# A change to a kernel

A Trainium2 kernel in raw Bass. Each change is traced through the code before it is run; then its result is given, and at the end why.

## The inputs

From the reference program:

~~~python
D_MODEL = 1024
BATCH = 1
SEQ = 256
DEPTH = 2
A_HEAD_DIM = 64
A_Q_HEADS = 8
A_KV_HEADS = 2
WINDOW = 128
ROPE_THETA = 10000.0
B_HEADS = 4
B_HEAD_DIM = 128
B_CONV = 4
B_CHUNK = 64
LRU_WIDTH = D_MODEL
LRU_BLOCKS = 4
LRU_CONV = 4
LRU_C = 8.0
D_FF = 4 * D_MODEL
A_Q_W = A_Q_HEADS * A_HEAD_DIM
A_KV_W = A_KV_HEADS * A_HEAD_DIM
B_W = B_HEADS * B_HEAD_DIM
HYB_SPLITS = (A_Q_W, A_KV_W, A_KV_W, 3 * B_W, B_W, B_HEADS, B_HEADS)
HYB_PROJ = A_Q_W + 2 * A_KV_W + 4 * B_W + 2 * B_HEADS
MIX_W = A_Q_W + B_W
N_HYB = (DEPTH + 1) // 2
N_REC = DEPTH // 2
DN_ALPHA = (2 * DEPTH) ** 0.25
DN_BETA = (8 * DEPTH) ** -0.25
LN_EPS = 1e-5
NORM_EPS = 1e-6
GRID_W = 64
CTX_LEN = 256
D_FF_2 = 4 * D_MODEL
N_MOD = 6
MLA_HEADS = 8
QK_NOPE = 64
QK_ROPE = 32
QK_DIM = QK_NOPE + QK_ROPE
V_DIM = 64
MLA_WIDTH = MLA_HEADS * V_DIM
Q_LORA = 256
KV_LORA = 128
AXIS_DIM = QK_ROPE // 2
Q_BLOCK = 128
SM_SCALE = 1.0 / math.sqrt(QK_DIM)
CONF_WIDTH = 256
CONF_K = 31
SC_WIDTH = 256
SC_K = 3
def setup_inputs(seed=0):
    out = dict(first_inputs(seed))
    for name, value in second_inputs(seed + 1).items():
        if name != "x":
            out[name + "_2"] = value
    return out
def setup_inputs(seed=0):
    import zlib
    import numpy as np
    out = dict(_drawn_inputs(seed))
    spreads = {}
    factors = {'hyb_sinks': 8.0,
     'hyb_a_log': 3.805,
     'hyb_norm_w': 8.0,
     'rec_conv_b': 3.165,
     'rec_b_a': 8.0,
     'rec_b_x': 8.0,
     'g_post_mix_2': 2.843,
     'g_post_mlp_2': 2.924,
     'g_q_2': 8.0,
     'g_kv_2': 3.548,
     'conf_dw_b_2': 7.486,
     'conf_ln_g_2': 4.164,
     'conf_ln_b_2': 8.0,
     'g_branch_2': 2.721}
    for name, (base, spread) in spreads.items():
        noise = np.random.default_rng([zlib.crc32(name.encode()), seed]).standard_normal(out[name].shape)
        drawn = base * np.exp(spread * noise) if base else spread * noise
        out[name] = __import__('jax').numpy.asarray(drawn.astype(out[name].dtype))
    for name, factor in factors.items():
        out[name] = (out[name] * factor).astype(out[name].dtype)
    return out
~~~

## The kernel

This version passes the check below. Parts that the changes do not touch are left out, as marked.

~~~python
import math
import numpy as np
import concourse.bass as bass
from concourse import mybir
F32 = mybir.dt.float32
F32R = mybir.dt.float32r
ALU = mybir.AluOpType
ACT = mybir.ActivationFunctionType
AX = mybir.AxisListType
P = 128
D = 1024
KT = D // P
SEQ = 256
CTX = 256
TB = SEQ + CTX
D_FF = 4096
DEPTH = 2
QUARTERS = D_FF // D
# ... lines 19 to 21 left out
A_DH = 64
# ... lines 23 to 28 left out
QK = 96
NOPE = 64
# ... lines 31 to 34 left out
N_MOD = 6
RAW_SLOTS = 8
SPLIT_SLOTS = 4
LEAD = SPLIT_SLOTS - 1
FIRST = 2
BANKS = 4
HYB_IN = 22
GATES = 4
L2_IN = 14
MLP_UNITS = 2 * KT * QUARTERS
MOD_UNITS = DEPTH * N_MOD * KT
_CHAIN = [("v_tok", 2), ("gram", 2), ("qk", 1), ("AT", 2)]
_CHAIN += [(f"{part}{level}", 1 if part == "MT" else 2) for level in range(1, 7) for part in ("MT", "TMT")]
# ... lines 48 to 69 stand in the diff
    ("ln1_g", 2 * KT), ("ln1_b", 2 * KT), ("ln2_g", 2 * KT), ("ln2_b", 2 * KT),
    ("cond", 2 * KT), ("b_mod", DEPTH * N_MOD * KT),
    ("g_pre_mix", 2 * KT), ("g_post_mix", 2 * KT), ("g_pre_mlp", 2 * KT), ("g_post_mlp", 2 * KT),
# ... lines 73 to 75 left out
PCOL, _at = {}, 0
for _name, _width in _PARAM_WIDTHS:
# ... lines 78 to 84 stand in the diff
    for name, width in widths:
        out[name] = at
        at += width
    return out, at
SCOL, N_SHARED = _columns(_SHARED)
HCOL, N_HYB = _columns(_HYB)
def program(nc, xT_in, ctxT_in, weights, params_in, shared_in, hyb_in, out):
    psum = nc.alloc_psum_tensor("psum", [P, 8, 512], F32)
    MODBANK = 7
    raw_ring = nc.alloc_sbuf_tensor("raw_ring", [P, RAW_SLOTS, D], F32)
    hi_ring = nc.alloc_sbuf_tensor("hi_ring", [P, SPLIT_SLOTS, D], F32R)
    lo_ring = nc.alloc_sbuf_tensor("lo_ring", [P, SPLIT_SLOTS, D], F32R)
# ... lines 97 to 101 left out
    shared = nc.alloc_sbuf_tensor("shared", [P, N_SHARED], F32)
    ones = nc.alloc_sbuf_tensor("ones", [P, P], F32)
    eps = nc.alloc_sbuf_tensor("eps", [P, 2], F32)
    stat = nc.alloc_sbuf_tensor("stat", [P, TB], F32)
# ... lines 106 to 115 stand in the diff
    nc.alloc_sbuf_tensor("soft_place", [P, 4, 32], F32)
    Y0 = (nc.sbuf_base + 63) // 64 * 64
# ... lines 118 to 123 left out
        def __call__(self, name, shape, dtype=F32):
# ... lines 125 to 180 left out
    def pcol(name, i=0, n=1):
        return par[:, PCOL[name] + i:PCOL[name] + i + n]
    def hc(name, n=P, i=0):
        return h_const[:, HCOL[name] + i:HCOL[name] + i + n]
    def sc(name, n=P):
        return shared[:, SCOL[name]:SCOL[name] + n]
    ident = sc("ident")
    def bc(ap, n):
        return ap.unsqueeze(1).broadcast_to([P, n, ap.shape[1]])
    def bank(b, n=512):
        return psum[:, b, 0:n]
    def cells(b, n, w):
        return psum[:, b:b + (n * w + 511) // 512, :].rearrange("p b c -> p (b c)")[:, 0:n * w].rearrange("p (n w) -> p n w", w=w)
# ... lines 194 to 201 stand in the diff
    pe_step, act_step, dve_step = sem("pe_step"), sem("act_step"), sem("dve_step")
    flags = {}
    def flag(name):
        if name not in flags:
            flags[name] = sem(name)
        return flags[name]
    class Link:
        def __init__(self, engine, step):
            self.engine, self.step, self.count = engine, step, 0
        def __call__(self, instruction):
            instruction.then_inc(self.step, 1)
            self.count += 1
            self.engine.wait_ge(self.step, self.count)
# ... lines 215 to 217 left out
            nc.scalar.preload_act_table_set("natural_log_exp_and_others")
            now["exp"] = True
# ... lines 220 to 233 stand in the diff
        pe.wait_ge(lo_ready, n + 1)
        if u >= BANKS:
            pe.wait_ge(drained[u % BANKS], turn)
        s = u % SPLIT_SLOTS
        for k in range(KT):
            if first:
                first(k)
            w_hi, w_lo = hi_ring[:, s, k * P:(k + 1) * P], lo_ring[:, s, k * P:(k + 1) * P]
# ... lines 242 to 244 left out
        last.then_inc(unit_done, 1)
    def first_units(pe, u, hi, lo, T, first, n=None, turn=lambda u: u // BANKS):
        n = u if n is None else n
        pe.wait_ge(lo_ready, n + FIRST)
        for v in range(u, u + FIRST):
            pe.wait_ge(drained[v % BANKS], turn(v))
        for k in range(KT):
            first(k)
            for v in range(u, u + FIRST):
                s = v % SPLIT_SLOTS
                w_hi, w_lo = hi_ring[:, s, k * P:(k + 1) * P], lo_ring[:, s, k * P:(k + 1) * P]
# ... lines 256 to 258 left out
                if k == KT - 1:
                    last.then_inc(unit_done, 1)
    def wait_unit(engine, u, n=None):
# ... lines 262 to 311 stand in the diff
    def row2(i):
        return h_small[:, i, :].rearrange("p (t h) -> p t h", t=2)
# ... lines 314 to 319 left out
    def hyb_pe(pe):
# ... lines 321 to 324 left out
                last = nc.tensor.matmul(psum[:, 4, 8 * t:8 * t + 8], x[:, k, t * P:(t + 1) * P], pcol("tail", 8 * k, 8),
                                        start=(k == 0), stop=(k == KT - 1))
        last.then_inc(flag("logits"), 1)
        for u in range(HYB_IN):
            unit(pe, u, x_hi, x_lo, SEQ, first=(lambda k: pe.wait_ge(x_ready, k + 1)) if u == 0 else None)
# ... lines 330 to 354 left out
        for t in range(2):
            last = nc.tensor.transpose(cells(0, 2, P)[:, t, :], h_vT[:, t * P:(t + 1) * P], ident)
        last.then_inc(flag("v_rows"), 1)
        pe.wait_ge(flag("conv_silu"), 12)
# ... lines 359 to 365 stand in the diff
        for p in range(PAIRS):
            last = nc.tensor.transpose(cells(3, PAIRS, P)[:, p, :], pair_cols(k_h, p), ident)
# ... lines 368 to 472 left out
        for u in range(U_HOUT, U_HOUT + KT):
            unit(pe, u, x_hi, x_lo, SEQ, first=(lambda k: pe.wait_ge(flag("merged"), 2)) if u == U_HOUT else None)
    def hyb_act(act, link):
# ... lines 476 to 484 stand in the diff
        exp_set()
        nc.scalar.activation(row(EXP_A, 0, 4), pcol("a_log", 0, 4), ACT.Exp).then_inc(flag("exp_abs"), 1)
        def silu(i):
            act.wait_ge(flag("conv_done"), i + 1)
            other_set()
            nc.scalar.activation(h_conv[:, i, :], h_conv[:, i, :], ACT.Silu).then_inc(flag("conv_silu"), 1)
# ... lines 491 to 567 left out
        for f in range(2):
# ... lines 569 to 578 left out
            nc.scalar.activation(h_pT[:, :, :].rearrange("p t c -> p (t c)").rearrange("p (j c) -> p j c", c=P), cells(2, 12, P),
                                 ACT.Copy).then_inc(flag("a_pT_ready"), 1)
        act.wait_ge(flag("o_gated"), 1)
        nc.scalar.activation(x_hi[:, 4:8, 0:SEQ], h_o, ACT.Copy).then_inc(flag("merged_hi"), 1)
        act.wait_ge(flag("a_out_ps"), 2)
        nc.scalar.activation(x_hi[:, 0:4, 0:SEQ], cells(5, 4, SEQ), ACT.Copy).then_inc(flag("merged_hi"), 1)
# ... lines 585 to 590 stand in the diff
        lo_split(dve, 0)
        for k in range(KT):
            dve.wait_ge(split_hi, k + 1)
            nc.vector.tensor_tensor(x_lo[:, k, 0:SEQ], x[:, k, 0:SEQ], x_hi[:, k, 0:SEQ].bitcast(F32), ALU.subtract).then_inc(x_ready, 1)
# ... lines 595 to 602 stand in the diff
        nc.vector.scalar_tensor_tensor(row(ABS), row(A_IN), -1.0, row(A_IN), ALU.mult, ALU.min).then_inc(flag("abs_a"), 1)
        def conv(i):
# ... lines 605 to 690 left out
        for part in range(2):
# ... lines 692 to 740 left out
        nc.vector.tensor_tensor(x_lo[:, 4:8, 0:SEQ], h_o, x_hi[:, 4:8, 0:SEQ].bitcast(F32), ALU.subtract).then_inc(flag("merged"), 1)
        dve.wait_ge(flag("merged_hi"), 2)
# ... lines 743 to 748 stand in the diff
            nc.vector.scalar_tensor_tensor(y[:, k, 0:SEQ], x[:, k, 0:SEQ], ALPHA, bank(u % BANKS, SEQ), ALU.mult,
                                           ALU.add).then_inc(drained[u % BANKS], 1)
            next_lo(dve, u)
# ... lines 752 to 760 left out
    def norm_pe(pe, n, T, mean=None):
        if mean:
            for k in range(KT):
                wait_drained(pe, mean[1] + k)
# ... lines 765 to 769 left out
            last = nc.tensor.matmul(bank(5, T), ones[:, :], sq[:, k, 0:T], start=(k == 0), stop=(k == KT - 1))
# ... lines 771 to 802 stand in the diff
            last = nc.vector.tensor_scalar(x[:, k, 0:T], normed[:, k % 2, 0:T], pcol(g, ln // 2 * KT + k), pcol(b, ln // 2 * KT + k),
                                           ALU.mult, ALU.add)
            if s is None:
                last.then_inc(flag("x_updated"), 1)
            else:
# ... lines 808 to 819 stand in the diff
        dve.wait_ge(flag("norm_rstd"), n + 1)
# ... lines 821 to 837 left out
    def mlp_pe(pe, m, base, T, s):
        with pe.Fori(0, QUARTERS) as i:
            turn = lambda u: i * 4 + u // BANKS
            first_units(pe, base, x_hi, x_lo, T, lambda k: pe.wait_ge(x_ready, KT * (s + 1) + k + 1), i * 16 + base, turn)
            for u in range(base + FIRST, base + KT):
                unit(pe, u, x_hi, x_lo, T, n=i * 16 + u, turn=turn(u))
            for j in range(KT):
                u = base + KT + j
                unit(pe, u, hid_hi, hid_lo, T,
                     first=(lambda k: pe.wait_ge(flag("hidden_ready"), i * KT + (KT * QUARTERS * m + k + 1))) if j == 0 else None,
                     n=i * 16 + u, turn=turn(u))
    def mlp_act(act, m, base, T):
        with act.Fori(0, QUARTERS) as i:
            for j in range(KT):
                u = base + j
                turn = i * 4 + u // BANKS
                wait_unit(act, u, i * 16 + u)
                if j >= 2:
                    act.wait_ge(flag("hidden_ready"), i * KT + (KT * QUARTERS * m + j - 1))
                nc.scalar.activation(relu[:, j % 2, 0:T], bank(u % BANKS, T), ACT.Relu).then_inc(drained[u % BANKS], 1)
# ... lines 858 to 877 stand in the diff
    r_hi = r("r_hi", [P, KT, SEQ], F32R)
# ... lines 879 to 886 left out
    def rec_pe(pe, s):
        first_units(pe, U_REC, x_hi, x_lo, SEQ, lambda k: pe.wait_ge(x_ready, KT * (s + 1) + k + 1))
        for u in range(U_REC + FIRST, U_REC + KT):
            unit(pe, u, x_hi, x_lo, SEQ)
        for b in range(GATES):
            u = U_GATES + b
            pe.wait_ge(lo_ready, u + 1)
            pe.wait_ge(drained[u % BANKS], u // BANKS)
# ... lines 895 to 897 left out
            for g, dst in enumerate((bank(u % BANKS), bank(4 + b % 2))):
                for m in range(2):
                    o = dst[:, m * SEQ:(m + 1) * SEQ]
                    for k in range(2):
                        c = (g * 4 + m * 2 + k) * P
                        w_hi, w_lo = hi_ring[:, u % SPLIT_SLOTS, c:c + P], lo_ring[:, u % SPLIT_SLOTS, c:c + P]
# ... lines 904 to 914 left out
    def rec_act(act, link, s):
# ... lines 916 to 919 left out
        for k in range(KT + 1):
# ... lines 921 to 924 left out
            if k:
                act.wait_ge(flag("r_conv"), k)
                nc.scalar.activation(r_hi[:, k - 1, :], r_x[:, k - 1, :], ACT.Copy).then_inc(flag("r_hi_ready"), 1)
        for b in range(GATES):
# ... lines 929 to 934 left out
            last.then_inc(drained[u % BANKS], 1)
# ... lines 936 to 942 left out
            for k in (2 * b, 2 * b + 1):
# ... lines 944 to 949 stand in the diff
        for h in range(2):
            c = slice(4 * h, 4 * h + 4)
            other_set()
            nc.scalar.activation(r_s[:, c, :], r_s[:, c, :], ACT.Sqrt, scale=-1.0).then_inc(flag("r_sqrt"), 1)
        for k in range(KT):
            u = U_RGELU + k
# ... lines 956 to 961 stand in the diff
        dve.wait_ge(flag("pads_set"), 1)
        lam = pcol("lam", 0, KT)
# ... lines 964 to 970 left out
        def lo(k):
            dve.wait_ge(flag("r_hi_ready"), k + 1)
            nc.vector.tensor_tensor(r_lo[:, k, :], r_x[:, k, :], r_hi[:, k, :].bitcast(F32), ALU.subtract).then_inc(flag("r_ready"), 1)
# ... lines 974 to 987 left out
        for b in range(GATES):
            next_lo(dve, U_GATES + b)
        turns = list(range(U_GATES + GATES, U_ROUT))
# ... lines 991 to 997 stand in the diff
            pass_units(1)
        for k in range(KT):
            dve.wait_ge(flag("r_decay"), k + 1)
            dve.wait_ge(flag("r_sqrt"), k // 4 + 1)
# ... lines 1002 to 1008 stand in the diff
        for k in range(KT):
# ... lines 1010 to 1017 stand in the diff
            nc.vector.scalar_tensor_tensor(y[:, k, 0:SEQ], x[:, k, 0:SEQ], ALPHA, bank(u % BANKS, SEQ), ALU.mult,
                                           ALU.add).then_inc(drained[u % BANKS], 1)
            next_lo(dve, u)
# ... lines 1021 to 1070 left out
    def l2_pe(pe, L):
        l, T, S = L.l, L.T, L.S
# ... lines 1073 to 1081 left out
                nc.tensor.matmul(psum[0:QK, 6, 0:SEQ], sc("rot2")[0:QK, 0:QK], c_kr[0:QK, 0:SEQ], start=True,
                                 stop=True).then_inc(flag("kr_rot"), 1)
# ... lines 1084 to 1090 left out
        def place(j):
# ... lines 1092 to 1098 left out
        for h in range(HEADS):
            o = place(job + h)[0:NOPE, 0:TB]
            w_hi, w_lo = (ring[:, s, h * NOPE:(h + 1) * NOPE] for ring in (hi_ring, lo_ring))
# ... lines 1102 to 1104 left out
        for t in range(4):
            o = place(job + HEADS + t)
            c = slice(t * P, (t + 1) * P)
            w_hi, w_lo = (ring[:, s, 512:1024] for ring in (hi_ring, lo_ring))
# ... lines 1109 to 1111 left out
        for half in range(2):
# ... lines 1113 to 1116 left out
            for h in range(4):
                o = place(job + HEADS + 4 + 4 * half + h)[0:QK, 0:T]
                for k in range(2):
                    c = (2 * h + k) * QK
                    w_hi, w_lo = hi_ring[:, s, c:c + QK], lo_ring[:, s, c:c + QK]
# ... lines 1122 to 1129 left out
                last = nc.tensor.matmul(psum[0:QK, 4 + 2 * g + h // 2, (h % 2) * SEQ:(h % 2 + 1) * SEQ], sc("rot2")[0:QK, 0:QK],
                                        c_Q[0:QK, 4 * g + h, 0:SEQ], start=True, stop=True)
# ... lines 1132 to 1136 left out
        def scores(i):
            st, h = L.heads[i]
            first, n = keys(st)
# ... lines 1140 to 1156 left out
        def out_of(i):
            st, h = L.heads[i]
            first, n = keys(st)
# ... lines 1160 to 1201 left out
        if len(L.heads) in L.hooks:
# ... lines 1203 to 1211 left out
    def l2_act(act, link, L):
        l, T, S = L.l, L.T, L.S
# ... lines 1214 to 1244 left out
        for j in range(L.jobs):
# ... lines 1246 to 1250 left out
            src = psum[:, j % BANKS, :]
# ... lines 1252 to 1312 left out
        if len(L.heads) in L.hooks:
# ... lines 1314 to 1337 left out
    def l2_dve(dve, link, L):
        l, T, S = L.l, L.T, L.S
# ... lines 1340 to 1345 left out
        def split(ap):
            return ap.rearrange("p (s t) -> p s t", s=S)
        R = slice(NOPE, QK)
        cos2, sin2 = sc("cos2", SEQ)[R, :], sc("sin2", SEQ)[R, :]
        taps = []
        def conf_tap(i, j):
            acc, src = split(c_conf[:, i, 0:T]), c_u[:, i, 0:S, j:j + SEQ]
# ... lines 1353 to 1356 left out
        def sc_tap(i, j):
            acc, src = split(c_sc[:, i, 0:T]), c_ch[:, i, 0:S, j:j + SEQ]
# ... lines 1359 to 1374 left out
        for j, name in enumerate(ORDER):
            u = L.base + j
            i = int(name[1]) if name[1] in "01" else 0
            if name[0] in "ah":
                wait_drained(dve, u - 1)
                wait_unit(dve, u)
                src = split(bank(u % BANKS, T))
# ... lines 1382 to 1487 left out
        if len(L.heads) in L.hooks:
# ... lines 1489 to 1496 left out
        for k in range(4, KT):
            dve.sem_inc(flag("normed_f32"), 1)
        for k in range(4, KT):
            dve.wait_ge(split_hi, KT * (L.split + 2) + k + 1)
            nc.vector.tensor_tensor(x_lo[:, k, 0:T], merged(k, T), x_hi[:, k, 0:T].bitcast(F32), ALU.subtract).then_inc(x_ready, 1)
        for k in range(KT):
# ... lines 1503 to 1523 stand in the diff
        def _(sp):
            def first_turn(a, b):
                for s in range(a, b):
                    sp.dma_start(raw_ring[:, s, :], weights[s]).then_inc(raw_loaded[s], 16)
            sp.dma_start(x[:, :, 0:SEQ], xT_in).then_inc(x_loaded, 16)
            first_turn(0, 1)
            sp.dma_start(par[:, :], params_in).then_inc(par_loaded, 16)
            first_turn(1, 5)
            sp.dma_start(h_const[:, :], hyb_in).then_inc(hyb_loaded, 16)
            first_turn(5, 7)
# ... lines 1534 to 1601 stand in the diff
                    wait_drained(act, base + MLP_UNITS - KT + k)
                    nc.scalar.activation(sq[:, k, 0:L.T], y[:, k, 0:L.T], ACT.Square).then_inc(flag("norm_sq"), 1)
                norm_rstd_act(act, link, L.norm + 3, L.T, 1)
        @block.vector
# ... lines 1606 to 1626 stand in the diff
                gated_dve(dve, link, L.norm + 3, L.T, L.l, 5)
        @block.tensor
        def _(pe):
# ... lines 1630 to 1634 left out
            norm_pe(pe, 2, SEQ, (2, U_ROUT))
            mlp_pe(pe, 1, U_MLP2, SEQ, 3)
# ... lines 1637 to 1648 stand in the diff
    part = w[rows, :][:, cols]
    return part.reshape(-1, P, part.shape[1]).transpose(1, 0, 2).reshape(P, -1)
def _column_units(w, start, count, rows=slice(0, D)):
# ... lines 1652 to 1660 left out
def _weight_stream(i):
# ... lines 1662 to 1678 left out
    for l in range(DEPTH):
        w = i["w_in_2"][l]
        conf, sc = 416, 928
# ... lines 1682 to 1692 left out
        for half in range(2):
            part = np.zeros((P, D), np.float32)
            part[:, 0:8 * QK] = q[:, 4 * half:4 * half + 4].reshape(P, -1)
            s.append(part)
        s += _column_units(i["w_o_2"][l], 0, KT)
        s += _mlp_stream(i["w_mlp_in_2"][l], i["w_mlp_out_2"][l])
# ... lines 1699 to 1707 stand in the diff
    both = lambda name: np.concatenate([_tiles(i[name][l]) for l in range(DEPTH)], axis=1)
    n12 = [4, 5, 6, 7, 0, 1, 2, 3, 8, 9, 10, 11]
# ... lines 1710 to 1715 left out
        "cond": np.stack([_tiles(i["c_2"][0]), _tiles(i["c_ctx_2"])], axis=2).reshape(P, -1),
# ... lines 1717 to 1726 left out
    return np.ascontiguousarray(np.concatenate([p[name] for name, _ in _PARAM_WIDTHS], axis=1))
def _constants():
    f = np.float32
    a = np.arange(P)
    half = A_DH // 2
# ... lines 1732 to 1751 left out
    cos2, sin2, rot2 = np.ones((P, SEQ), f), np.zeros((P, SEQ), f), np.zeros((P, P), f)
    for d in range(QK - NOPE):
        pos = (t // 64 if d < axis else t % 64).astype(f)
        angle = (pos * inv[d % (axis // 2)]).astype(f)
        cos2[NOPE + d], sin2[NOPE + d] = np.cos(angle), np.sin(angle)
        if d % axis < axis // 2:
# ... lines 1758 to 1764 stand in the diff
    return np.ascontiguousarray(a.T.reshape(KT, P, -1).transpose(1, 0, 2))
def layout(inputs):
    i = {name: np.asarray(v) for name, v in inputs.items()}
    shared, hyb = _constants()
# ... lines 1769 to 1780 left out
~~~

## The check

Each version is built for the chip and then run in the instruction-level simulator with its race detector on. The run must end, and the outputs must be finite and agree with the reference within bounds. A version can fail by a data race, a semaphore race, a deadlock, NaN or inf, wrong values, a read of memory that it has not written, or a refusal by the build. The simulator fills memory that was never written with NaN and refuses most reads of bytes that still belong to an earlier tile.

## Change 1, to the kernel above

~~~diff
--- before.py
+++ after.py
@@ -48,22 +48,26 @@
 _CHAIN += [("wT", 2), ("S", 1), ("wS", 2), ("o", 3), ("o_sums", 4), ("scores0", 3), ("probs0", 1), ("scores1", 3), ("probs1", 1),
            ("merge", 3)]
 _NORM = lambda n: [(f"mean{n}", 2), (f"norm{n}", 4)]
-_STREAM = [HYB_IN] + _CHAIN + [KT] + _NORM(0) + [MLP_UNITS] + _NORM(1) + [KT, GATES, ("gates", 4), KT, ("scan", 20), KT] + _NORM(2)
+_STREAM = [HYB_IN] + _CHAIN + [KT] + _NORM(0) + [MLP_UNITS] + _NORM(1) + [KT, GATES, ("gates", 4), KT, ("scan", 8), KT] + _NORM(2)
 _STREAM += [MLP_UNITS] + _NORM(3)
-_at, _starts, MOD_RANGE = 0, [], {}
+L2_UNITS = L2_IN + 3 + KT + MLP_UNITS
+_STREAM += [("pre_mix", 6), L2_IN + 3 + KT, ("pre_mlp", 6), MLP_UNITS, L2_UNITS]
+UNIT_AT, MOD_AT, STREAM, MOD_RANGE, _starts = [], [], [], {}, []
 for _item in _STREAM:
-    _n = _item if isinstance(_item, int) else _item[1]
     if isinstance(_item, int):
-        _starts.append(_at)
+        _starts.append(len(UNIT_AT))
+        for _ in range(_item):
+            STREAM.append(("unit", len(UNIT_AT)))
+            UNIT_AT.append(len(STREAM) - 1)
     else:
-        MOD_RANGE[_item[0]] = range(_at, _at + _n)
-    _at += _n
-U_HYB, U_HOUT, U_MLP1, U_REC, U_GATES, U_RGELU, U_ROUT, U_MLP2 = _starts
-U_L2 = _at
-MOD_INDEX = {u: m for m, u in enumerate(u for r in MOD_RANGE.values() for u in r)}
-assert len(MOD_INDEX) == MOD_UNITS, len(MOD_INDEX)
-L2_UNITS = L2_IN + 3 + KT + MLP_UNITS
-UNITS = U_L2 + DEPTH * L2_UNITS
+        MOD_RANGE[_item[0]] = range(len(MOD_AT), len(MOD_AT) + _item[1])
+        for _ in range(_item[1]):
+            STREAM.append(("mod", len(MOD_AT)))
+            MOD_AT.append(len(STREAM) - 1)
+U_HYB, U_HOUT, U_MLP1, U_REC, U_GATES, U_RGELU, U_ROUT, U_MLP2, U_L2, U_MLP3 = _starts[:10]
+AFTER_MODS = {u + i for u in (U_HOUT, U_MLP1, U_REC, U_ROUT, U_MLP2, U_L2, U_MLP3) for i in range(LEAD)}
+UNITS = len(UNIT_AT)
+assert len(MOD_AT) == MOD_UNITS
 _PARAM_WIDTHS = [
     ("hyb_conv", 12 * B_TAPS), ("norm_w", 1), ("sinks", A_HEADS), ("a_log", B_HEADS), ("dt_bias", B_HEADS),
     ("rec_conv", KT * B_TAPS), ("rec_conv_b", KT), ("b_a", KT), ("b_x", KT), ("lam", KT),
@@ -78,7 +82,7 @@
     PCOL[_name] = _at
     _at += _width
 N_PARAMS = _at
-_SHARED = [("ident", P), ("rot2", P), ("cos2", SEQ), ("sin2", SEQ)]
+_SHARED = [("ident", P), ("rot2", P), ("cos2", SEQ), ("sin2", SEQ), ("fold", 2)]
 _HYB = [("rot1", P), ("tri", P), ("incl", P), ("low1", P), ("up", 7 * P), ("cos1", SEQ), ("sin1", SEQ), ("window", 2 * P)]
 def _columns(widths):
     at, out = 0, {}
@@ -106,10 +110,9 @@
     rstd = nc.alloc_sbuf_tensor("rstd", [P, TB], F32)
     normed = nc.alloc_sbuf_tensor("normed", [P, 2, TB], F32)
     coef = nc.alloc_sbuf_tensor("coef", [P, DEPTH, N_MOD, KT, 2], F32)
-    silu_c = nc.alloc_sbuf_tensor("silu_c", [P, KT, 2], F32)
-    cond = nc.alloc_sbuf_tensor("cond", [P, KT, 4], F32R)
+    cond = nc.alloc_sbuf_tensor("cond", [P, KT, 32], F32)
     mod_rows = nc.alloc_sbuf_tensor("mod_rows", [P, 2 * P], F32)
-    mod_sums = nc.alloc_sbuf_tensor("mod_sums", [P, MOD_UNITS * 4], F32)
+    mod_sums = nc.alloc_sbuf_tensor("mod_sums", [P, 2 * MOD_UNITS], F32)
     LAM_AT = (nc.sbuf_base + 31) // 32 * 32
     nc.alloc_sbuf_tensor("lam_place", [P, 6, KT], F32)
     SOFT_AT = (nc.sbuf_base + 31) // 32 * 32
@@ -194,8 +197,7 @@
     def sem(name):
         return nc.alloc_semaphore(name)
     raw_loaded = [sem(f"raw_loaded{s}") for s in range(RAW_SLOTS)]
-    rounding = sem("rounding")
-    hi_ready, lo_ready, unit_done = sem("hi_ready"), sem("lo_ready"), sem("unit_done")
+    hi_ready, lo_ready, unit_done, mod_done = sem("hi_ready"), sem("lo_ready"), sem("unit_done"), sem("mod_done")
     drained = [sem(f"drained{b}") for b in range(BANKS)]
     x_loaded, shared_loaded, par_loaded, hyb_loaded, ctx_loaded = sem("x_loaded"), sem("shared_loaded"), sem("par_loaded"), sem("hyb_loaded"), sem("ctx_loaded")
     consts_set, split_hi, x_ready = sem("consts_set"), sem("split_hi"), sem("x_ready")
@@ -220,14 +222,16 @@
     def other_set():
         now["exp"] = False
     HYB_TILES = 12
-    def lo_split(dve, u, n=None):
-        n = u if n is None else n
-        dve.wait_ge(hi_ready, n + 1)
-        nc.vector.tensor_tensor(lo_ring[:, u % SPLIT_SLOTS, :], raw_ring[:, u % RAW_SLOTS, :],
+    def lo_split(dve, u):
+        dve.wait_ge(hi_ready, u + 1)
+        nc.vector.tensor_tensor(lo_ring[:, u % SPLIT_SLOTS, :], raw_ring[:, UNIT_AT[u] % RAW_SLOTS, :],
                                 hi_ring[:, u % SPLIT_SLOTS, :].bitcast(F32), ALU.subtract).then_inc(lo_ready, 1)
     def next_lo(dve, u):
-        if u + LEAD < UNITS:
+        if u + LEAD < UNITS and u + LEAD not in AFTER_MODS:
             lo_split(dve, u + LEAD)
+    def first_los(dve, u):
+        for v in range(u, u + LEAD):
+            lo_split(dve, v)
     def unit(pe, u, hi, lo, T, first=None, n=None, turn=None):
         n = u if n is None else n
         turn = u // BANKS if turn is None else turn
@@ -262,50 +266,54 @@
         engine.wait_ge(unit_done, (u if n is None else n) + 1)
     def wait_drained(engine, u, turn=None):
         engine.wait_ge(drained[u % BANKS], (u // BANKS if turn is None else turn) + 1)
+    ROWS_AT, SUMS_AT = 0, 2 * P
+    SUMS_PLACES = ["merge", "pre_mix", "pre_mlp"]
+    SUMS_TAKEN = [0] + [MOD_RANGE[place][-1] // 2 + 1 for place in SUMS_PLACES]
     def turn_group(pe, g):
         pe.wait_ge(flag("rows_read"), g + 1)
-        if g:
-            pe.wait_ge(flag("group_copied"), g)
         for j in range(2):
-            c = 256 + 8 * (g % 4) + 4 * j
-            last = nc.tensor.transpose(psum[:, MODBANK, c:c + 4], mod_rows[0:4, j * P:(j + 1) * P], ident[0:4, 0:4])
+            c = SUMS_AT + 4 * g + 2 * j
+            last = nc.tensor.matmul(psum[:, MODBANK, c:c + 2], mod_rows[:, j * P:(j + 1) * P], sc("fold", 2), start=True, stop=True)
         last.then_inc(flag("group_turned"), 1)
     def mods(pe, place):
-        for u in MOD_RANGE[place]:
-            g, half = divmod(MOD_INDEX[u], 2)
-            pe.wait_ge(lo_ready, u + 1)
-            pe.wait_ge(drained[u % BANKS], u // BANKS)
+        for m in MOD_RANGE[place]:
+            g, half = divmod(m, 2)
+            slot, turn = MOD_AT[m] % RAW_SLOTS, MOD_AT[m] // RAW_SLOTS
+            pe.wait_ge(raw_loaded[slot], 16 * turn + 16)
             if half == 0 and g:
                 pe.wait_ge(flag("rows_read"), g)
-                if g >= 2:
-                    pe.wait_ge(flag("group_copied"), g - 1)
+            if half == 0 and g in SUMS_TAKEN[1:]:
+                pe.wait_ge(flag("sums_taken"), SUMS_TAKEN.index(g))
             for k in range(4):
                 q = 4 * half + k
-                w_hi, w_lo = (ring[:, u % SPLIT_SLOTS, 2 * k * P:2 * (k + 1) * P] for ring in (hi_ring, lo_ring))
-                nc.tensor.matmul(psum[0:4, MODBANK, 0:2 * P], cond[:, q, 0:4], w_hi, start=(q == 0), stop=False)
-                last = nc.tensor.matmul(psum[0:2, MODBANK, 0:2 * P], cond[:, q, 0:2], w_lo, start=False,
-                                        stop=(q == KT - 1))
-            last.then_inc(unit_done, 1)
-            pe.sem_inc(drained[u % BANKS], 1)
-            if half and g:
+                last = nc.tensor.matmul(psum[32 * k:32 * k + 32, MODBANK, ROWS_AT:ROWS_AT + 2 * P], cond[:, q, :],
+                                        raw_ring[:, slot, 2 * k * P:2 * (k + 1) * P], start=(half == 0), stop=(half == 1))
+            last.then_inc(mod_done, 1)
+            if half and g not in SUMS_TAKEN:
                 turn_group(pe, g - 1)
-    def copy_group(dve, g):
-        dve.wait_ge(flag("group_turned"), g + 1)
-        c = 256 + 8 * (g % 4)
-        nc.vector.tensor_copy(mod_sums[:, 8 * g:8 * g + 8], psum[:, MODBANK, c:c + 8]).then_inc(flag("group_copied"), 1)
-    def pass_mod(dve, u):
-        g, half = divmod(MOD_INDEX[u], 2)
-        if half:
-            wait_unit(dve, u)
-            if g:
-                dve.wait_ge(flag("group_turned"), g)
-            nc.vector.tensor_copy(mod_rows[0:4, :], psum[0:4, MODBANK, 0:2 * P]).then_inc(flag("rows_read"), 1)
-            if g:
-                copy_group(dve, g - 1)
-        next_lo(dve, u)
+        if place in SUMS_PLACES:
+            turn_group(pe, MOD_RANGE[place][-1] // 2)
     def next_mods(dve, place):
-        for u in MOD_RANGE[place]:
-            pass_mod(dve, u)
+        for m in MOD_RANGE[place]:
+            g, half = divmod(m, 2)
+            if half:
+                rows_wait(dve, g)
+                nc.vector.tensor_copy(mod_rows[:, :], psum[:, MODBANK, ROWS_AT:ROWS_AT + 2 * P]).then_inc(flag("rows_read"), 1)
+    def next_mods_act(act, place, part=None):
+        for m in (MOD_RANGE[place] if part is None else MOD_RANGE[place][part]):
+            g, half = divmod(m, 2)
+            if half:
+                rows_wait(act, g)
+                nc.scalar.activation(mod_rows[:, :], psum[:, MODBANK, ROWS_AT:ROWS_AT + 2 * P], ACT.Copy).then_inc(flag("rows_read"), 1)
+    def rows_wait(engine, g):
+        engine.wait_ge(mod_done, 2 * g + 2)
+        if g:
+            engine.wait_ge(flag("group_turned"), g)
+    def take_sums(dve, n):
+        a, b = SUMS_TAKEN[n], SUMS_TAKEN[n + 1]
+        dve.wait_ge(flag("group_turned"), b)
+        nc.vector.tensor_copy(mod_sums[:, 4 * a:4 * b], psum[:, MODBANK, SUMS_AT + 4 * a:SUMS_AT + 4 * b]).then_inc(flag("sums_taken"), 1)
+        dve.wait_ge(flag("sums_taken"), n + 1)
     BETA, ABS, EXP_ABS, NEG, S1, S2, POLY, RELU_A, G_STEP, EXP_A, G, EXP_G, TAIL, BETA_G, TMP, A_IN = range(16)
     def row(i, a=0, b=PAIRS):
         return h_small[:, i, a:b]
@@ -359,7 +367,7 @@
         for p in range(PAIRS):
             last = nc.tensor.transpose(cells(1, PAIRS, P)[:, p, :], pair_cols(v_h, p), ident)
         last.then_inc(flag("v_tok"), 1)
-        pe.wait_ge(flag("cond_split"), 1)
+        pe.wait_ge(flag("cond_set"), 1)
         mods(pe, "v_tok")
         pe.wait_ge(flag("qk_rotated"), 1)
         pe.wait_ge(flag("conv_normed"), 1)
@@ -476,9 +484,7 @@
         act.wait_ge(consts_set, 1)
         act.wait_ge(par_loaded, 16)
         other_set()
-        nc.scalar.activation(silu_c[:, :, :].rearrange("p k s -> p (k s)"), pcol("cond", 0, 2 * KT), ACT.Silu).then_inc(flag("silu_c"), 1)
-        act.wait_ge(flag("silu_c"), 1)
-        nc.scalar.activation(cond[:, :, 0:2], silu_c[:, :, :], ACT.Copy).then_inc(flag("cond_hi"), 1)
+        nc.scalar.activation(cond[:, :, 0:2], pcol("cond", 0, 2 * KT).rearrange("p (k s) -> p k s", s=2), ACT.Silu).then_inc(flag("cond_set"), 1)
         act.wait_ge(x_loaded, 16)
         for k in range(KT):
             nc.scalar.activation(x_hi[:, k, 0:SEQ], x[:, k, 0:SEQ], ACT.Copy).then_inc(split_hi, 1)
@@ -585,6 +591,7 @@
     def hyb_dve(dve, link):
         link(nc.vector.memset(ones[:, :], 1.0))
         link(nc.vector.memset(eps[:, 0:1], LN_EPS))
+        link(nc.vector.memset(cond[:, :, :], 0.0))
         nc.vector.memset(eps[:, 1:2], EPS).then_inc(consts_set, 1)
         link(nc.vector.memset(h_pad[:, :, 0:B_TAPS - 1], 0.0))
         dve.wait_ge(x_loaded, 16)
@@ -595,8 +602,6 @@
         for u in range(1, LEAD):
             lo_split(dve, u)
         dve.wait_ge(par_loaded, 16)
-        dve.wait_ge(flag("cond_hi"), 1)
-        nc.vector.tensor_tensor(cond[:, :, 2:4], silu_c[:, :, :], cond[:, :, 0:2].bitcast(F32), ALU.subtract).then_inc(flag("cond_split"), 1)
         dve.wait_ge(flag("logits"), 1)
         link(nc.vector.tensor_copy(h_lg[:, :, :].rearrange("p t c -> p (t c)"), psum[:, 4, 0:16]))
         link(nc.vector.tensor_tensor(row2(A_IN), h_lg[:, :, 4:8], bc(pcol("dt_bias", 0, 4), 2), ALU.add))
@@ -743,6 +748,9 @@
         nc.vector.tensor_tensor(x_lo[:, 0:4, 0:SEQ], cells(5, 4, SEQ), x_hi[:, 0:4, 0:SEQ].bitcast(F32),
                                 ALU.subtract).then_inc(flag("merged"), 1)
         next_mods(dve, "merge")
+        first_los(dve, U_HOUT)
+        take_sums(dve, 0)
+        coef_dve(dve, link, 0)
         for u in range(U_HOUT, U_HOUT + KT):
             k = u - U_HOUT
             wait_unit(dve, u)
@@ -771,32 +779,34 @@
         last.then_inc(flag("norm_sum"), 1)
         if mean:
             mods(pe, f"norm{mean[0]}")
-            if mean[0] == 3:
-                turn_group(pe, MOD_UNITS // 2 - 1)
     def norm_rstd_act(act, link, n, T, e):
         act.wait_ge(flag("norm_sum"), n + 1)
         exp_set()
         link(nc.scalar.activation(stat[:, 0:T], bank(5, T), ACT.Ln, bias=eps[:, e:e + 1], scale=1.0 / D))
         exp_set()
         nc.scalar.activation(rstd[:, 0:T], stat[:, 0:T], ACT.Exp, scale=-0.5).then_inc(flag("norm_rstd"), 1)
-    def squares_act(act, n, T, src, name, at):
+    def squares_act(act, n, T, src, name, at, place=None):
         for k in range(KT):
             act.wait_ge(flag(name), at + k + 1)
             nc.scalar.activation(sq[:, k, 0:T], src[:, k, 0:T], ACT.Square).then_inc(flag("norm_sq"), 1)
-    def split_act(act, s, T, src):
+        if place:
+            next_mods_act(act, place)
+    def split_act(act, s, T, src, place=None):
         for k in range(KT):
             act.wait_ge(flag("normed_f32"), KT * s + k + 1)
             nc.scalar.activation(x_hi[:, k, 0:T], src[:, k, 0:T], ACT.Copy).then_inc(split_hi, 1)
+            if place and 2 * k + 2 <= len(MOD_RANGE[place]):
+                next_mods_act(act, place, slice(2 * k, 2 * k + 2))
     def split_dve(dve, s, k, T, src):
         dve.wait_ge(split_hi, KT * (s + 1) + k + 1)
         nc.vector.tensor_tensor(x_lo[:, k, 0:T], src[:, k, 0:T], x_hi[:, k, 0:T].bitcast(F32), ALU.subtract).then_inc(x_ready, 1)
-    LN_AFTER = (1, 3, 5, 7)
-    def layer_norm_dve(dve, link, n, ln, g, b, s):
+    def layer_norm_dve(dve, link, n, ln, g, b, s, ahead):
         T = SEQ
         dve.wait_ge(flag("mean_ps"), ln + 1)
         for k in range(KT):
             nc.vector.scalar_tensor_tensor(y[:, k, 0:T], bank(4, T), -1.0 / D, y[:, k, 0:T], ALU.mult, ALU.add).then_inc(flag("centered"), 1)
-        next_mods(dve, f"mean{ln}")
+        if ahead is not None:
+            first_los(dve, ahead)
         dve.wait_ge(flag("norm_rstd"), n + 1)
         for k in range(KT):
             link(nc.vector.tensor_tensor(normed[:, k % 2, 0:T], y[:, k, 0:T], rstd[:, 0:T], ALU.mult))
@@ -808,12 +818,8 @@
                 last.then_inc(flag("normed_f32"), 1)
                 if k:
                     split_dve(dve, s, k - 1, T, x)
-                if k in LN_AFTER:
-                    pass_mod(dve, MOD_RANGE[f"norm{ln}"][LN_AFTER.index(k)])
         if s is not None:
             split_dve(dve, s, KT - 1, T, x)
-        else:
-            next_mods(dve, f"norm{ln}")
     def streams(T):
         return [(i, slice(i * SEQ, (i + 1) * SEQ)) for i in range(T // SEQ)]
     def modulated_dve(dve, link, n, T, l, part, s):
@@ -858,20 +864,21 @@
                 wait_drained(act, u, turn)
                 nc.scalar.activation(hid_hi[:, j, 0:T], relu[:, j % 2, 0:T], ACT.Square).then_inc(flag("hidden_hi"), 1)
     def mlp_dve(dve, m, base, T):
-        with dve.Fori(0, QUARTERS) as i:
+        for i in range(QUARTERS):
+            first = base + 2 * KT * i
             for j in range(KT):
-                u = base + j
-                dve.wait_ge(flag("hidden_hi"), i * KT + (KT * QUARTERS * m + j + 1))
+                n = KT * (QUARTERS * m + i) + j + 1
+                dve.wait_ge(flag("hidden_hi"), n)
                 nc.vector.tensor_tensor(relu2[:, j % 2, 0:T], relu[:, j % 2, 0:T], relu[:, j % 2, 0:T], ALU.mult).then_inc(flag("hidden_sq"), 1)
-                dve.wait_ge(flag("hidden_sq"), i * KT + (KT * QUARTERS * m + j + 1))
+                dve.wait_ge(flag("hidden_sq"), n)
                 nc.vector.tensor_tensor(hid_lo[:, j, 0:T], relu2[:, j % 2, 0:T], hid_hi[:, j, 0:T].bitcast(F32),
                                         ALU.subtract).then_inc(flag("hidden_ready"), 1)
-                lo_split(dve, u + LEAD, i * 16 + (u + LEAD))
+                next_lo(dve, first + j)
             for j in range(KT):
-                u = base + KT + j
-                wait_unit(dve, u, i * 16 + u)
+                u = first + KT + j
+                wait_unit(dve, u)
                 nc.vector.tensor_tensor(y[:, j, 0:T], bank(u % BANKS, T), y[:, j, 0:T], ALU.add).then_inc(drained[u % BANKS], 1)
-                lo_split(dve, u + LEAD, i * 16 + (u + LEAD))
+                next_lo(dve, u)
     r = Region(M0, END)
     r_pad = r("r_pad", [P, KT, SEQ + B_TAPS - 1])
     r_x = r("r_x", [P, KT, SEQ])
@@ -944,6 +951,7 @@
                 other_set()
                 nc.scalar.activation(r_s[:, k, :], r_t[:, k, :], ACT.Tanh, scale=r_lam[:, 5, k:k + 1]).then_inc(flag("r_tanh"), 1)
         act.wait_ge(flag("r_tanh"), KT)
+        next_mods_act(act, "gates")
         for k in range(KT):
             exp_set()
             nc.scalar.activation(r_t[:, k, :], r_t[:, k, :], ACT.Exp, scale=r_lam[:, 4, k:k + 1]).then_inc(flag("r_decay"), 1)
@@ -956,6 +964,7 @@
             wait_unit(act, u)
             other_set()
             nc.scalar.activation(r_gate[:, k, :], bank(u % BANKS, SEQ), ACT.Gelu_apprx_tanh).then_inc(drained[u % BANKS], 1)
+        next_mods_act(act, "scan")
         split_act(act, s + 1, SEQ, r_q)
     def rec_dve(dve, link, s):
         nc.vector.memset(r_pad[:, :, 0:B_TAPS - 1], 0.0).then_inc(flag("pads_set"), 1)
@@ -991,7 +1000,7 @@
         def pass_units(n):
             for _ in range(min(n, len(turns))):
                 u = turns.pop(0)
-                (pass_mod if u in MOD_INDEX else next_lo)(dve, u)
+                next_lo(dve, u)
         for k in range(KT):
             dve.wait_ge(flag("gate_i_read"), k // 2 + 1)
             link(nc.vector.tensor_tensor(r_i[:, k, :], r_i[:, k, :], r_x[:, k, :], ALU.mult))
@@ -1002,7 +1011,8 @@
             link(nc.vector.scalar_tensor_tensor(r_s[:, k, :], r_t[:, k, :], 1.0, r_s[:, k, :], ALU.add, ALU.mult))
             link(nc.vector.tensor_tensor(r_s[:, k, :], r_s[:, k, :], r_i[:, k, :], ALU.mult))
             link(nc.vector.tensor_tensor_scan(r_q[:, k, :], r_t[:, k, :], r_s[:, k, :], 0.0, ALU.mult, ALU.add))
-            pass_units(3)
+        assert not turns
+        first_los(dve, U_ROUT)
         for k in range(KT):
             wait_drained(dve, U_RGELU + k)
             nc.vector.tensor_tensor(r_q[:, k, :], r_q[:, k, :], r_gate[:, k, :], ALU.mult).then_inc(flag("normed_f32"), 1)
@@ -1010,8 +1020,6 @@
             if k == 0:
                 wait_unit(dve, U_RGELU + KT - 1)
             split_dve(dve, s + 1, k, SEQ, r_q)
-            pass_units(1)
-        assert not turns
         for k in range(KT):
             u = U_ROUT + k
             wait_unit(dve, u)
@@ -1503,21 +1511,17 @@
             u = L.base + L2_IN + 3 + k
             wait_unit(dve, u)
             next_lo(dve, u)
-    def coef_dve(dve, link):
-        copy_group(dve, MOD_UNITS // 2 - 1)
-        dve.wait_ge(flag("group_copied"), MOD_UNITS // 2)
-        for l in range(DEPTH):
-            n = N_MOD * KT
-            c = coef[:, l].rearrange("p m k s -> p (m k) s")
-            sums = mod_sums[:, 4 * n * l:4 * n * (l + 1)].rearrange("p (m a s) -> p m a s", a=2, s=2)
-            link(nc.vector.tensor_tensor(c, sums[:, :, 0], sums[:, :, 1], ALU.add))
-            link(nc.vector.tensor_tensor(c, c, pcol("b_mod", n * l, n).unsqueeze(2).broadcast_to([P, n, 2]), ALU.add))
-            for part, g in ((1, "g_pre_mix"), (4, "g_pre_mlp")):
-                gain = pcol(g, KT * l, KT).unsqueeze(2).broadcast_to([P, KT, 2])
-                link(nc.vector.scalar_tensor_tensor(coef[:, l, part], coef[:, l, part], 1.0, gain, ALU.add, ALU.mult))
-            for part, g in ((2, "g_post_mix"), (5, "g_post_mlp")):
-                gain = pcol(g, KT * l, KT).unsqueeze(2).broadcast_to([P, KT, 2])
-                link(nc.vector.tensor_tensor(coef[:, l, part], coef[:, l, part], gain, ALU.mult))
+    def coef_dve(dve, link, l):
+        n = N_MOD * KT
+        c = coef[:, l].rearrange("p m k s -> p (m k) s")
+        sums = mod_sums[:, 2 * n * l:2 * n * (l + 1)].rearrange("p (m s) -> p m s", s=2)
+        link(nc.vector.tensor_tensor(c, sums, pcol("b_mod", n * l, n).unsqueeze(2).broadcast_to([P, n, 2]), ALU.add))
+        for part, g in ((1, "g_pre_mix"), (4, "g_pre_mlp")):
+            gain = pcol(g, KT * l, KT).unsqueeze(2).broadcast_to([P, KT, 2])
+            link(nc.vector.scalar_tensor_tensor(coef[:, l, part], coef[:, l, part], 1.0, gain, ALU.add, ALU.mult))
+        for part, g in ((2, "g_post_mix"), (5, "g_post_mlp")):
+            gain = pcol(g, KT * l, KT).unsqueeze(2).broadcast_to([P, KT, 2])
+            link(nc.vector.tensor_tensor(coef[:, l, part], coef[:, l, part], gain, ALU.mult))
     LAYERS = [Layer(l) for l in range(DEPTH)]
     with nc.Block() as block:
         @block.sync
@@ -1534,68 +1538,55 @@
             sp.dma_start(shared[:, :], shared_in).then_inc(shared_loaded, 16)
             first_turn(7, RAW_SLOTS)
             sp.dma_start(x[:, :, SEQ:TB], ctxT_in).then_inc(ctx_loaded, 16)
-            def load(n, s, tail=None):
-                sp.wait_ge(lo_ready, n - RAW_SLOTS + 1)
-                src = weights[n] if isinstance(n, int) else weights[bass.ds(n, 1)].rearrange("o p c -> (o p) c")
-                sp.dma_start(raw_ring[:, s, :], src).then_inc(raw_loaded[s], 16)
-            def load_units(a, b):
-                while a < b and a % RAW_SLOTS:
-                    load(a, a % RAW_SLOTS)
-                    a += 1
-                full = (b - a) // RAW_SLOTS
-                if full > 1:
-                    with sp.Fori(0, full) as i:
-                        for s in range(RAW_SLOTS):
-                            load(i * RAW_SLOTS + (a + s), s)
-                    a += full * RAW_SLOTS
-                for n in range(a, b):
-                    load(n, n % RAW_SLOTS)
-            load_units(RAW_SLOTS, LOADED)
+            def load(n):
+                kind, i = STREAM[n - RAW_SLOTS]
+                if kind == "unit":
+                    sp.wait_ge(lo_ready, i + 1)
+                else:
+                    sp.wait_ge(mod_done, i + 1)
+                sp.dma_start(raw_ring[:, n % RAW_SLOTS, :], weights[n]).then_inc(raw_loaded[n % RAW_SLOTS], 16)
+            for n in range(RAW_SLOTS, len(STREAM)):
+                load(n)
             sp.wait_ge(flag("x_updated"), KT + 4 * KT)
             sp.dma_start(out, x[:, :, 0:SEQ]).then_inc(flag("stored"), 16)
             sp.wait_ge(flag("stored"), 16)
         @block.gpsimd
         def _(pool):
-            def round_unit(s, loaded):
-                pool.wait_ge(raw_loaded[s], loaded)
-                pool.sem_inc(rounding, 1)
-                nc.gpsimd.tensor_scalar(hi_ring[:, s % SPLIT_SLOTS, :], raw_ring[:, s, :], 1.0, 0.0, ALU.mult, ALU.add).then_inc(hi_ready, 1)
-            for s in range(RAW_SLOTS):
-                if s >= SPLIT_SLOTS:
-                    pool.wait_ge(unit_done, s - SPLIT_SLOTS + 1)
-                round_unit(s, 16)
-            with pool.Fori(1, LOADED // RAW_SLOTS) as i:
-                for s in range(RAW_SLOTS):
-                    pool.wait_ge(unit_done, i * RAW_SLOTS + (s - SPLIT_SLOTS + 1))
-                    round_unit(s, i * 16 + 16)
+            for u in range(UNITS):
+                slot, turn = UNIT_AT[u] % RAW_SLOTS, UNIT_AT[u] // RAW_SLOTS
+                pool.wait_ge(raw_loaded[slot], 16 * turn + 16)
+                if u >= SPLIT_SLOTS:
+                    pool.wait_ge(unit_done, u - SPLIT_SLOTS + 1)
+                nc.gpsimd.tensor_scalar(hi_ring[:, u % SPLIT_SLOTS, :], raw_ring[:, slot, :], 1.0, 0.0, ALU.mult, ALU.add).then_inc(hi_ready, 1)
         @block.scalar
         def _(act):
             link = Link(act, act_step)
             hyb_act(act, link)
-            squares_act(act, 0, SEQ, y, "centered", 0)
+            squares_act(act, 0, SEQ, y, "centered", 0, "mean0")
             norm_rstd_act(act, link, 0, SEQ, 0)
-            split_act(act, 0, SEQ, x)
+            split_act(act, 0, SEQ, x, "norm0")
             mlp_act(act, 0, U_MLP1, SEQ)
-            squares_act(act, 1, SEQ, y, "centered", KT)
+            squares_act(act, 1, SEQ, y, "centered", KT, "mean1")
             norm_rstd_act(act, link, 1, SEQ, 0)
-            split_act(act, 1, SEQ, x)
+            split_act(act, 1, SEQ, x, "norm1")
             rec_act(act, link, 1)
-            squares_act(act, 2, SEQ, y, "centered", 2 * KT)
+            squares_act(act, 2, SEQ, y, "centered", 2 * KT, "mean2")
             norm_rstd_act(act, link, 2, SEQ, 0)
-            split_act(act, 3, SEQ, x)
+            split_act(act, 3, SEQ, x, "norm2")
             mlp_act(act, 1, U_MLP2, SEQ)
-            squares_act(act, 3, SEQ, y, "centered", 3 * KT)
+            squares_act(act, 3, SEQ, y, "centered", 3 * KT, "mean3")
             norm_rstd_act(act, link, 3, SEQ, 0)
+            next_mods_act(act, "norm3")
             act.wait_ge(ctx_loaded, 16)
             for L in LAYERS:
                 squares_act(act, L.norm, TB, x, "x_updated", L.updated - KT)
                 norm_rstd_act(act, link, L.norm, TB, 1)
-                split_act(act, L.split, TB, y)
+                split_act(act, L.split, TB, y, None if L.l else "pre_mix")
                 l2_act(act, link, L)
                 norm_rstd_act(act, link, L.norm + 1, L.T, 1)
                 squares_act(act, L.norm + 2, L.T, x, "x_updated", L.updated)
                 norm_rstd_act(act, link, L.norm + 2, L.T, 1)
-                split_act(act, L.split + 2, L.T, y)
+                split_act(act, L.split + 2, L.T, y, None if L.l else "pre_mlp")
                 base = L.base + L2_IN + 3 + KT
                 mlp_act(act, 2 + L.l, base, L.T)
                 for k in range(KT):
@@ -1606,21 +1597,29 @@
         def _(dve):
             link = Link(dve, dve_step)
             hyb_dve(dve, link)
-            layer_norm_dve(dve, link, 0, 0, "ln1_g", "ln1_b", 0)
+            layer_norm_dve(dve, link, 0, 0, "ln1_g", "ln1_b", 0, U_MLP1)
             link(nc.vector.tensor_scalar(y[:, :, 0:SEQ], x[:, :, 0:SEQ], ALPHA, None, ALU.mult))
             mlp_dve(dve, 0, U_MLP1, SEQ)
-            layer_norm_dve(dve, link, 1, 1, "ln2_g", "ln2_b", 1)
+            layer_norm_dve(dve, link, 1, 1, "ln2_g", "ln2_b", 1, U_REC)
             rec_dve(dve, link, 1)
-            layer_norm_dve(dve, link, 2, 2, "ln1_g", "ln1_b", 3)
+            layer_norm_dve(dve, link, 2, 2, "ln1_g", "ln1_b", 3, U_MLP2)
             link(nc.vector.tensor_scalar(y[:, :, 0:SEQ], x[:, :, 0:SEQ], ALPHA, None, ALU.mult))
             mlp_dve(dve, 1, U_MLP2, SEQ)
-            layer_norm_dve(dve, link, 3, 3, "ln2_g", "ln2_b", None)
-            coef_dve(dve, link)
+            layer_norm_dve(dve, link, 3, 3, "ln2_g", "ln2_b", None, None)
             for L in LAYERS:
+                if L.l == 0:
+                    first_los(dve, U_L2)
                 modulated_dve(dve, link, L.norm, TB, L.l, 0, L.split)
+                if L.l == 0:
+                    take_sums(dve, 1)
                 l2_dve(dve, link, L)
                 gated_dve(dve, link, L.norm + 1, L.T, L.l, 2)
+                if L.l == 0:
+                    first_los(dve, U_MLP3)
                 modulated_dve(dve, link, L.norm + 2, L.T, L.l, 3, L.split + 2)
+                if L.l == 0:
+                    take_sums(dve, 2)
+                    coef_dve(dve, link, 1)
                 dve.wait_ge(x_ready, KT * (L.split + 4))
                 link(nc.vector.memset(y[:, :, 0:L.T], 0.0))
                 mlp_dve(dve, 2 + L.l, L.base + L2_IN + 3 + KT, L.T)
@@ -1637,12 +1636,15 @@
             norm_pe(pe, 3, SEQ, (3, U_MLP2 + MLP_UNITS - KT))
             for L in LAYERS:
                 norm_pe(pe, L.norm, TB)
+                if L.l == 0:
+                    mods(pe, "pre_mix")
                 l2_pe(pe, L)
                 norm_pe(pe, L.norm + 1, L.T)
                 norm_pe(pe, L.norm + 2, L.T)
+                if L.l == 0:
+                    mods(pe, "pre_mlp")
                 mlp_pe(pe, 2 + L.l, L.base + L2_IN + 3 + KT, L.T, L.split + 2)
                 norm_pe(pe, L.norm + 3, L.T)
-LOADED = (UNITS + LEAD + RAW_SLOTS - 1) // RAW_SLOTS * RAW_SLOTS
 def _tiles(v):
     return np.asarray(v).reshape(-1, P).T
 def _unit(w, rows, cols):
@@ -1699,9 +1701,9 @@
     main = iter(s)
     mod = [unit for l in range(DEPTH) for g in range(N_MOD * KT // 2)
            for unit in _halves(i["w_mod_2"][l], slice(2 * P * g, 2 * P * (g + 1)))]
-    s = [mod[MOD_INDEX[u]] if u in MOD_INDEX else next(main) for u in range(UNITS)]
+    s = [mod[n] if kind == "mod" else next(main) for kind, n in STREAM]
     assert next(main, None) is None
-    return np.stack(s + [np.zeros((P, D), np.float32)] * (LOADED - UNITS))
+    return np.stack(s)
 def _params(i):
     bc = lambda v: np.broadcast_to(np.asarray(v).reshape(1, -1), (P, np.size(v)))
     conv = lambda w, order: np.asarray(w).reshape(w.shape[0], -1, P)[:, order].transpose(2, 1, 0).reshape(P, -1)
@@ -1758,7 +1760,8 @@
             rot2[NOPE + d + axis // 2, NOPE + d] = -1
         else:
             rot2[NOPE + d - axis // 2, NOPE + d] = 1
-    shared = {"ident": np.eye(P, dtype=f), "rot2": rot2, "cos2": cos2, "sin2": sin2}
+    fold = (a[:, None] % 32 == np.arange(2)[None, :]).astype(f)
+    shared = {"ident": np.eye(P, dtype=f), "rot2": rot2, "cos2": cos2, "sin2": sin2, "fold": fold}
     pack = lambda d, widths: np.ascontiguousarray(np.concatenate([d[n] for n, _ in widths], axis=1).astype(f))
     return pack(shared, _SHARED), pack(hyb, _HYB)
 def _features_first(a):
~~~

### Trace

1. The diff in order, without judgement.
- Stream tables: units and mods numbered apart; `STREAM`, `UNIT_AT`, `MOD_AT`, `AFTER_MODS`; scan 20 to 8, new places `pre_mix` and `pre_mlp`.
- `fold` in shared; `silu_c` dropped; `cond` F32 `[P,KT,32]`; `mod_sums` halved.
- `rounding` dropped, `mod_done` added; `lo_split`, `next_lo`, `first_los`.
- `mods`, `turn_group`, `next_mods_act`, `take_sums` on bank 7; flags `rows_read`, `group_turned`, `sums_taken`.
- `cond_set`; memset of `cond`; `take_sums(0)` and `coef_dve` 0 before `U_HOUT`.
- Row copies move to ACT in the norms, gates and scan; `mlp_dve` unrolled; `rec_dve` turns.
- SP load and Pool rounding unrolled; the block bodies; host packing.

2. Counts. The chain is 2+2+1+2=7, plus 6*3=18, plus 23, so 48. Norms 0 and 1 give 12, gates 4, scan 8, norms 2 and 3 give 12: 84. The new places bring it to 96=`MOD_UNITS`. Starts are 0, 22, 30, 94, 102, 106, 114, 122, 186, 211, 275; `_starts[:10]` takes ten. 186+89=275 matches layer 1, and `UNITS`=364. The second KT after `GATES` is `U_RGELU`, as unpacked.

3. `SUMS_TAKEN` = [0, 24, 45, 48]. Sums end at column 256+4*48=448, below 512. `take_sums` copies columns 0:96, 96:180 and 180:192 of `mod_sums`, which has 192. `coef_dve(l)` reads 96l to 96l+96. Layer 0 is complete after `merge`, layer 1 after `pre_mlp`.

4. Arithmetic of one group. Quadrant k receives q=k and q=4+k, with start at half 0 and stop at half 1. `fold` is 1 where p%32==s, so a column of `mod_rows` yields the sum over four quadrants for stream s. Columns 2 to 31 of `cond` are zero from the memset. Column 4g+2j+s is chunk 2g+j, matching `(m s)`. The values hold.

5. Can a `start=True` clear another open group? The Trainium skill's PSUM page says the bits clear over the bank for each written quadrant, data untouched. The four rows groups lie in four quadrants, thus independent. The fold matmul spans all quadrants, but `turn_group(g-1)` is issued after half 1 of g, when the rows are finished. A group split across places, such as m=4 in `qk` and m=5 in `AT`, has no turn between. Finished sums keep their data.

6. Operands: F32 `cond` `[128,32]` stationary, F32 raw moving `[128,256]`, output starting at partition 0, 32, 64 or 96. The TensorE page allows those column starts. All four use the full row range, so the different-row-tile hazard does not arise.

7. Rows handshake, g=25. PE half 0 (m=50) waits `rows_read` 25; ACT has copied group 24. After m=51, `turn_group(24)` runs; ACT waits `mod_done` 52 and `group_turned` 25, then overwrites `mod_rows`. PE m=52 waits `rows_read` 26. Reader and writer of bank 7 alternate. At g=24 and g=45 the previous turn already closed its place, and half 0 waits `sums_taken` 1 or 2, so the DVE sums read cannot meet PE writes or ACT row reads.

8. Semaphore race on `rows_read`, with DVE then ACT incrementing? DVE makes 24 (through `merge`). ACT's first is behind `group_turned` 24, which PE raises after waiting `rows_read` 24. The increments are ordered. `mod_done`, `group_turned` and `lo_ready` each have one engine.

9. Raw ring. `load(n)` waits for item n-8: `lo_ready` for a unit, which follows the Pool read through `hi_ready`, or `mod_done` for a mod. The last reader is covered, and only one DMA per slot is in flight.

10. Deadlock at `first_los(dve, U_MLP1)`. With HOUT at p..p+7, mods at p+8..13, MLP units at p+14..16: the third load needs mod 48 only. It needs `sums_taken` 1, set earlier; DVE has already issued `centered`. It proceeds.

11. `first_los(dve, U_L2)` precedes `modulated_dve`. Final MLP units at a..a+7, twelve mods, L2 at a+20..22. Loads need items a+12..a+14: m=82, 83, 84. m=84 sits in `pre_mix`, after `norm_pe(L.norm)`, which needs squares of the already updated x and ACT's `norm3` copies. m=84 waits `rows_read` 42, which those copies provide. m=86 would need a DVE-dependent copy, but it is not required here. Closes by one mod. For `U_MLP3` the third load needs m=90, `rows_read` 45 and `sums_taken` 2, all past except m=90 itself, which PE issues after `norm_pe(pe, L.norm + 2, L.T)`, whose squares need the x that `gated_dve` has already updated.

12. Recurrent block. Eight `turns`, popped one per k in the first loop; the calls for RGELU 5 to 7 skip ROUT through `AFTER_MODS`, so the assert holds. RGELU 4 needs the unit_done of RGELU 0, hence mods 60 to 63, hence ACT's `gates` copies after `r_tanh`. Do ACT's tanh steps wait on later DVE products? Lines 936 to 942 are left out; `gate_i_read`, which DVE awaits here, comes from ACT's side, and the printed lines show no cycle. For ROUT, the third load needs mod 66, hence ACT's group 32 copy after the Gelus, all of whose units were already split. The second loop's `r_sqrt` and `r_decay` come from ACT before the Gelus.

13. Bank 7 in layer 0: Q rotations address `4 + 2 * g + h // 2`, up to 7. Could PE overwrite sums before `take_sums(1)`? Only three L2 units are split beforehand; unit 3 needs `next_lo` in `l2_dve`, after `take_sums` and its completion wait. The rotation comes after all inputs. The `pre_mlp` writes come after `norm_pe(L.norm + 2)`, whose squares need the gated result.

14. Numbering: `drained` and `unit_done` now count units only, matching `u // BANKS`, with 16 units per quarter keeping turns at +4. `U_L2`%4 is 2, as before with 96 more. `mlp_dve` uses absolute u, agreeing with PE's `i*16+u`.

15. First writes. DVE's memset of `cond` finishes through `link` before `consts_set`; ACT waits that and `par_loaded`, writes, and raises `cond_set`; PE waits it. `mod_rows` is written on 128 partitions before folding. `fold` arrives with `ident`, whose transposes PE already uses. SBUF changes: +896-64-768+8, about 72 bytes.

16. Weighing: no fault stands. The riskiest new access is the third L2 lead split, whose raw slot depends on a PE mod in the following phase; `mods(pe, "pre_mix")` directly after `norm_pe(pe, L.norm, TB)` closes it. The residue is the left-out waits of the recurrent block and L2. The forecast is a pass.

Verdict before the run: it passes the check (chance of passing: 80 in 100).

### Result

The version passed the check. It also gave the right result on a Trainium2 chip.

## Why change 1 passed

A near version deadlocked:

~~~text
DeadlockException: Deadlock detected!
simulate(): machine quiescent with 53 timeline(s) still parked — deadlock:
  core 0 I-11948: parked on SemWait { wait: SyncWait { sync_type: semaphore, id: 169, ant_name: Some("rows_read"), wait_mode: sem_ge_imm, wait_value: Some(45), wait_reg: None }, receive_overhead_ns: 29 }
  core 0 I-1683: parked on SemWait { wait: SyncWait { sync_type: semaphore, id: 105, ant_name: Some("raw_loaded5"), wait_mode: sem_ge_imm, wait_value: Some(624), wait_reg: None }, receive_overhead_ns: 8 }
[cut]
~~~

From that version to this one:

~~~diff
--- before.py
+++ after.py
@@ -49,8 +49,8 @@
            ("merge", 3)]
 _NORM = lambda n: [(f"mean{n}", 2), (f"norm{n}", 4)]
-_STREAM = [HYB_IN] + _CHAIN + [KT] + _NORM(0) + [MLP_UNITS] + _NORM(1) + [KT, GATES, ("gates", 2), KT, ("scan", 8), KT] + _NORM(2)
+_STREAM = [HYB_IN] + _CHAIN + [KT] + _NORM(0) + [MLP_UNITS] + _NORM(1) + [KT, GATES, ("gates", 4), KT, ("scan", 8), KT] + _NORM(2)
 _STREAM += [MLP_UNITS] + _NORM(3)
 L2_UNITS = L2_IN + 3 + KT + MLP_UNITS
-_STREAM += [("pre_mix", 6), L2_IN + 3 + KT, ("pre_mlp", 8), MLP_UNITS, L2_UNITS]
+_STREAM += [("pre_mix", 6), L2_IN + 3 + KT, ("pre_mlp", 6), MLP_UNITS, L2_UNITS]
 UNIT_AT, MOD_AT, STREAM, MOD_RANGE, _starts = [], [], [], {}, []
 for _item in _STREAM:
~~~

The place that decides it is `first_los(dve, U_MLP3)`, which DVE issues before `modulated_dve(dve, link, L.norm + 2, ...)`. Its third unit, 211+2=213, is stream item 213+96=309, in ring slot 5. By the code, `load(n)` must wait for item 301, eight back.

In both versions item 301 is mod 90, half 0 of group 45, which waits `rows_read` 45: ACT must have copied group 44 (mods 88 and 89). Here `("pre_mix", 6)` holds mods 84 to 89, so ACT copies group 44 in the earlier `split_act(..., "pre_mix")`, before DVE reaches this place.

In the near version gates had 2, so `pre_mix` held 82 to 87 and `pre_mlp` 88 to 95. Group 44's copy then stood in the `pre_mlp` split, after `act.wait_ge(flag("normed_f32"), ...)`. By its argument `L.split + 2`, DVE raises that only in the `modulated_dve` call behind the blocked `first_los`; the body of `modulated_dve` is left out. DVE waited for item 309, SP for mod 90, PE for ACT, ACT for DVE.

The message fits: `rows_read` wait 45, and `raw_loaded5` wait 624 = 16*39, turn 38, item 38*8+5=309. The engines are not named; likely PE and Pool. The rule comes from the code and the message.

The trace in hindsight. The forecast was right. Step 11 decided it: "the third load needs m=90, `rows_read` 45 and `sums_taken` 2, all past", exactly the wait on which the near version hung. It gives that place one sentence without naming the ACT copy of group 44, and step 16 ranks the L2 lead split as riskier, though both third loads need the first mod of their place and so close by the same margin.

One sentence of step 2 is false as written: the first `KT` after `GATES` is `U_RGELU` (106), and the second is `U_ROUT` (114). The slip does not touch the forecast, since the unpacking is right. The stream starts, 96 mods, 364 units, `SUMS_TAKEN` and 72 bytes recount correctly.

Step 12 rested on left-out lines, 936 to 942 and the recurrent PE order; step 13 leaned on unprinted L2 order. The simulator pass settles both doubts for the simulated runs, and the chip gave the right result in its own run.

To carry over. When weight loads share a ring with items whose consumption needs another engine's copy, find for each look-ahead split the item one ring length back, and check that the copy it waits for does not depend on work the splitting engine issues later.
